# A change to a kernel

A Trainium2 kernel in Tile. Each change is traced through the code before it is run; then its result is given, and at the end why.

## The inputs

From the reference program:

~~~python
D_MODEL = 2048
BATCH = 1
SEQ = 256
DEPTH = 1
D_RNN = 2048
N_RNN_BLOCKS = 8
RNN_BLOCK = D_RNN // N_RNN_BLOCKS
CONV_WIDTH = 4
LRU_C = 8.0
N_Q_HEADS = 32
N_KV_HEADS = 4
HEAD_DIM = 64
Q_GROUP = N_Q_HEADS // N_KV_HEADS
WINDOW = 128
ATTN_BLOCK = 128
ROPE_THETA = 10000.0
D_FF = 4 * D_MODEL
RMS_EPS = 1e-6
NEG_INF = -1e30
IN_SPLITS = (D_RNN, D_RNN, N_Q_HEADS * HEAD_DIM, N_KV_HEADS * HEAD_DIM, N_KV_HEADS * HEAD_DIM, D_MODEL, D_MODEL)
IN_OFFSETS = tuple(int(o) for o in np.cumsum(IN_SPLITS)[:-1])
D_IN = int(sum(IN_SPLITS))
Q_CHUNK = 128
A_CONFIGS = ((128, 1), (512, 4), (2048, 16))
N_A_GROUPS = len(A_CONFIGS)
A_HEADS_PER_GROUP = 4
A_HEADS = N_A_GROUPS * A_HEADS_PER_GROUP
A_BLOCK = 128
B_HEADS = 8
MOBA_BLOCK = 256
MOBA_TOPK = 3
C_KV_HEADS = 3
C_GROUP = 4
C_HEADS = C_KV_HEADS * C_GROUP
CMP_STRIDE = 16
CMP_LEN = 2 * CMP_STRIDE
CMP_HIDDEN = 128
SLC_BLOCK = 64
SLC_TOPN = 16
WIN = 512
FORCE_SCORE = 1e9
N_HEADS = A_HEADS + B_HEADS + C_HEADS
def setup_inputs(seed=0):
    out = dict(first_inputs(seed))
    for name, value in second_inputs(seed + 1).items():
        if name != "x":
            out[name + "_2"] = value
    return out
def setup_inputs(seed=0):
    import zlib
    import numpy as np
    out = dict(_drawn_inputs(seed))
    spreads = {}
    factors = {'b_rg_a': 8.0,
     'b_rg_x': 8.0,
     'attn_sinks': 3.353,
     'norm_attn_2': 4.933,
     'conv_b_2': 6.184,
     'norm_mlp_2': 5.65}
    for name, (base, spread) in spreads.items():
        noise = np.random.default_rng([zlib.crc32(name.encode()), seed]).standard_normal(out[name].shape)
        drawn = base * np.exp(spread * noise) if base else spread * noise
        out[name] = __import__('jax').numpy.asarray(drawn.astype(out[name].dtype))
    for name, factor in factors.items():
        out[name] = (out[name] * factor).astype(out[name].dtype)
    return out
~~~

## The kernel

This version passes the check below. Parts that the changes do not touch are left out, as marked.

~~~python
import math
from contextlib import ExitStack
import numpy as np
import concourse.bass as bass
import concourse.tile as tile
from concourse import mybir
from concourse.masks import make_identity
from concourse._compat import with_exitstack
F32 = mybir.dt.float32
F32R = mybir.dt.float32r
I32 = mybir.dt.int32
AF = mybir.ActivationFunctionType
ALU = mybir.AluOpType
PSUM = bass.MemoryType.PSUM
D, S, P, DH = 2048, 256, 128, 64
EPS = 1e-6
NEG = -1e30
BIG = 3.0e38
A_W, B_W = 2304, 1536
C_BASE = A_W + B_W
FF2 = 5632
A_CONFIGS = ((128, 1), (512, 4), (2048, 16))
FF2_PARTS = (6, 6, 5, 5)
GELU_C = math.sqrt(2.0 / math.pi)
PAIRED = ([(o, k) for k in range(5) for o in range(2)] + [(0, 5), (0, 6), (0, 7), (1, 5), (1, 6), (1, 7)])
MADE_AT = (0, 1, 2, 3, 4, 6, 7, 8)
PC = {}
_n = 0
for _name, _w in (("g_mix_pre", 16), ("g_mix_post", 16), ("g_mlp_pre", 16), ("g_mlp_post", 16),
                  ("g_attn2", 16), ("g_mlp2", 16), ("g_final", 16), ("conv_w", 64), ("conv_b", 16),
                  ("b_rg_a", 16), ("b_rg_x", 16), ("lam", 16), ("conv2_w", 264), ("conv2_b", 88),
                  ("inv_freq", 1), ("sgn", 1)):
    PC[_name] = _n
    _n += _w
NPC = _n
def q_heads(j):
    return (j, 8 + j) if j < 8 else (8 + j, 16 + j)
def ar(a, n):
    return np.arange(a, a + n)
def head_cols(base, heads):
    return np.concatenate([ar(base + h * DH, DH) for h in heads])
def make_plan():
    plan = []
    def group(key, src, cols, kps):
        for kp in kps:
            plan.append((src, [key], 2 * kp, cols))
    def tall(name, src, kts):
        blocks = [((name, m), kt) for m in range(12, 16) for kt in kts]
        for i in range(0, len(blocks), 8):
            plan.append((src, blocks[i:i + 8], None, None))
    def paired(g0, g1, src, cols0, cols1):
        for o, kp in PAIRED:
            group((g0, g1)[o], src, (cols0, cols1)[o], (kp,))
    paired(("yr", 0), ("yr", 1), "w_in", ar(2048, 512), ar(2560, 512))
    for g in range(2, 4):
        group(("yr", g), "w_in", ar(2048 + 512 * g, 512), range(8))
    def around_gates(key, cols, n):
        for kp in range(8):
            group(key, "w_in", cols, (kp,))
            if n >= 0 and kp in (1, 4):
                k = n + (kp == 4)
                plan.append((("w_rg", k), [("rg", k)], 0, ar(0, 512)))
    for g in range(4):
        group(("xr", g), "w_in", ar(512 * g, 512), range(8))
        cols = np.concatenate([head_cols(4096, q_heads(j)) for j in range(4 * g, 4 * g + 4)])
        around_gates(("q", g), cols, 2 * g - 2)
    around_gates(("kv", 0), ar(6144, 512), 6)
    for g in range(4):
        group(("gr", g), "w_in", ar(6656 + 512 * g, 512), range(8))
        group(("pr", g), "w_rnn_proj", ar(512 * g, 512), range(8))
    for g in range(4):
        group(("ga", g), "w_in", ar(8704 + 512 * g, 512), range(8))
        group(("pa", g), "w_attn_proj", ar(512 * g, 512), range(8))
    for g in range(3):
        group(("wo", g), "w_out", ar(512 * g, 512), range(8))
    tall("wo", "w_out", range(16))
    for c in range(4):
        if c == 0:
            paired(("up", 0, 0), ("up", 0, 1), "w_mlp_up", ar(0, 512), ar(512, 512))
        for g in range(2 if c == 0 else 0, 4):
            group(("up", c, g), "w_mlp_up", ar(2048 * c + 512 * g, 512), range(8))
        for g in range(4 if c < 3 else 3):
            group(("dn", c, g), "w_mlp_down", ar(512 * g, 512), range(8 * c, 8 * c + 8))
    tall("dn", "w_mlp_down", range(48, 64))
    qc, kvc = C_BASE, C_BASE + 768
    def kv(i, h):
        return ar(kvc + i * 192 + h * DH, DH)
    c0 = np.concatenate([kv(0, 0), kv(0, 1), kv(0, 2), kv(1, 0), kv(1, 1), kv(1, 2), kv(2, 0), kv(4, 0)])
    c1 = np.concatenate([kv(2, 1), kv(4, 1), kv(2, 2), kv(4, 2), ar(qc, 256)])
    c2 = ar(qc + 256, 512)
    cv = np.concatenate([ar(kvc + 3 * 192, 192), ar(kvc + 5 * 192, 192), ar(kvc + 1152, 36)])
    paired(("c", 0), ("c", 1), "w_in_2", c0, c1)
    group(("c", 2), "w_in_2", c2, range(8))
    group(("cv", 0), "w_in_2", cv, range(8))
    for g in range(3):
        group(("a", g), "w_in_2", ar(768 * g, 512), range(8))
    av = np.concatenate([ar(768 * g + 512, 256) for g in range(3)])
    for g in range(2):
        group(("av", g), "w_in_2", av[384 * g:384 * g + 384], range(8))
    group(("b", 0), "w_in_2", ar(A_W, 512), range(8))
    group(("b", 1), "w_in_2", ar(A_W + 512, 512), range(8))
    group(("bv", 0), "w_in_2", ar(A_W + 1024, 512), range(8))
    for g in range(2):
        group(("wo2", g), "w_out_2", ar(512 * g, 512), (5, 6, 7, 0, 1, 2))
    for g in range(2):
        group(("wo2", g), "w_out_2", ar(512 * g, 512), (3, 4))
    for g in range(2, 4):
        group(("wo2", g), "w_out_2", ar(512 * g, 512), range(8))
    i0 = 0
    for c, n in enumerate(FF2_PARTS):
        for i in range(i0, i0 + n):
            group(("up2", i), "w_up_2", np.concatenate([ar(256 * i, 256), ar(FF2 + 256 * i, 256)]), range(8))
        e = i0 + n
        for g, kps in ((0, range(i0, e - 1)), (1, range(i0, e - 2)), (0, (e - 1,)), (1, (e - 2, e - 1)),
                       (2, range(i0, e)), (3, range(i0, e if c < 3 else i0))):
            group(("dn2", c, g), "w_down_2", ar(512 * g, 512), kps)
        i0 += n
    tall("dn2", "w_down_2", range(2 * (i0 - n), 2 * i0))
    return plan
PLAN = make_plan()
KIND = ["big" if c[3] is None or len(c[3]) == 512 else c[1][0][0] for c in PLAN]
NBIG = KIND.count("big")
SPLIT_AHEAD, RAW_BUFS = 4, 4
NHALF = 60
SLOT_NS = 2600.0
WARM = (9, 6, 6)
SIDE_NS = 500.0
BUDGET = 0.92
class Meter:
    def __init__(self, engine, fixed, rate):
        self.engine, self.fixed, self.rate, self.ns = engine, fixed, rate, 0.0
    def __getattr__(self, name):
        f = getattr(self.engine, name)
        def call(*args, **kw):
            out = kw.get("out", args[0] if args else None)
            n = 1
            for d in out.shape[1:]:
                n *= d
            self.ns += self.fixed + n * self.rate * (2 if name == "tensor_tensor_scan" else 1)
            return f(*args, **kw)
        return call
@with_exitstack
def two_block_kernel(ctx, tc, xT, pos, wbig, wcv, wav, par, sinks, tblT, onehot, tmask, mask1,
                     cmask, cw1, cw2, cpe, out):
    nc = tc.nc
    DVE, ACT, POOL, PE = nc.vector, nc.scalar, nc.gpsimd, nc.tensor
    DVE, ACT = Meter(DVE, 70.0, 1.05), Meter(ACT, 180.0, 0.84)
    const = ctx.enter_context(tc.tile_pool(name="const", bufs=1))
    ring = ctx.enter_context(tc.tile_pool(name="ring", bufs=1))
    halves = ctx.enter_context(tc.tile_pool(name="halves", bufs=NHALF))
    misc = ctx.enter_context(tc.tile_pool(name="misc", bufs=1))
    psum = ctx.enter_context(tc.tile_pool(name="psum", bufs=1, space=PSUM))
    dram = ctx.enter_context(tc.tile_pool(name="dram", bufs=1, space=bass.MemoryType.DRAM))
    ctx.enter_context(tc.manual_schedule())
    uid = [0]
    def nm(s):
        uid[0] += 1
        return f"{s}_{uid[0]}"
    def half(dt=F32, shape=(P, 2, S)):
        return halves.tile(list(shape), dt, tag="half", name=nm("half"))
    def mt(shape, tag, bufs=1, dt=F32):
        return misc.tile(shape, dt, tag=tag, bufs=bufs, name=nm(tag))
    def ps(tag, bufs):
        return psum.tile([P, 512], F32, tag=tag, bufs=bufs, name=nm(tag))
    def b2(ap):
        return ap[:, None, :].to_broadcast([P, 2, S])
    NS = len(PLAN)
    crit, pre, post, work = ([[] for _ in range(NS + 32)] for _ in range(4))
    first, last = {}, {}
    nmat = {}
    for i, (_, blocks, k0, _) in enumerate(PLAN):
        for bl in blocks:
            key = bl if k0 is not None else bl[0]
            first.setdefault(key, i)
            last[key] = i
            nmat[key] = nmat.get(key, 0) + (2 if k0 is not None else 1)
    tall_keys = {bl[0] for _, blocks, k0, _ in PLAN if k0 is None for bl in blocks}
    side, reuse, prev = {}, {}, None
    turns = ([], [])
    for _, blocks, k0, _ in PLAN:
        for bl in blocks:
            key = bl if k0 is not None else bl[0]
            if key not in side:
                side[key] = 1 - side[prev] if prev else 0
                turns[side[key]].extend([key] * (1 if key in tall_keys else 2))
            prev = key
    for turn in turns:
        for key, again in zip(turn, turn[2:] + [None] * 2):
            reuse.setdefault(key, first[again] if again else NS + 31)
    par_t = const.tile([P, NPC], F32, name="par_t")
    pos_i = half(I32, (P, S))
    snk = const.tile([P, 32], F32, name="snk")
    nsnk = const.tile([P, 32], F32, name="nsnk")
    msk1 = const.tile([P, S], F32, name="msk1")
    cmk = const.tile([P, 2, 2, 16], F32, name="cmk")
    ident = const.tile([P, P], F32, name="ident")
    identS = const.tile([P, P], F32, name="identS")
    ones = const.tile([P, 1], F32, name="ones")
    x3 = [mt([P, 3, S], "x3", 2) for _ in range(2)]
    CQ, SQ, CK = (x3[0][:, i, :] for i in range(3))
    SK, nz, rst = (x3[1][:, i, :] for i in range(3))
    hba = const.tile([P, 16], F32, name="hba")
    hbx = const.tile([P, 16], F32, name="hbx")
    c4 = const.tile([P, 16], F32, name="c4")
    nc4 = const.tile([P, 16], F32, name="nc4")
    halfpi = const.tile([P, 1], F32, name="halfpi")
    pads = [const.tile([P, 2, 260], F32, name=f"pad{i}") for i in range(2)]
    u_dram = dram.tile([32, 384], F32, name="u_dram")
    def col(name, i=0):
        c = PC[name] + i
        return par_t[:, c:c + 1]
    x_in = [half() for _ in range(8)]
    NG = PC["conv_w"]
    nc.scalar.dma_start(par_t[:, :NG], par[:, :NG])
    warm = const.tile([P, 1], F32, name="warm")
    DVE.memset(warm, 0.0)
    ACT.activation(warm, warm, AF.Copy)
    raws, highs, splits, srcs = {}, {}, {}, []
    cnt = {"big": 0, "cv": 0, "av": 0}
    for k, c in zip(KIND, PLAN):
        srcs.append((k, cnt[k], 512 if k == "big" else len(c[3])))
        cnt[k] += 1
    def halved(i):
        return (slice(0, 1), slice(1, 2)) if i == 0 else (slice(0, 2),)
    def issue_dma(i):
        if i >= NS:
            return
        k, n, w = srcs[i]
        t = ring.tile([P, 2, 512], F32, tag="raw", bufs=RAW_BUFS, name=nm("raw"))
        ap = {"big": wbig, "cv": wcv, "av": wav}[k][n]
        for a in halved(i):
            nc.sync.dma_start(t[:, a, :w], ap[:, a, :])
        raws[i] = t
    def issue_high(i):
        if i >= NS:
            return
        w = srcs[i][2]
        highs[i] = H = ring.tile([P, 2, 512], F32R, tag="wH", bufs=SPLIT_AHEAD + 1, name=nm("wH"))
        for a in halved(i):
            ACT.activation(H[:, a, :w], raws[i][:, a, :w], AF.Copy)
    def issue_low(i):
        if i >= NS:
            return
        w = srcs[i][2]
        t, H = raws.pop(i), highs.pop(i)
        L = ring.tile([P, 2, 512], F32R, tag="wL", bufs=SPLIT_AHEAD, name=nm("wL"))
        for a in halved(i):
            DVE.tensor_tensor(L[:, a, :w], t[:, a, :w], H[:, a, :w].bitcast(F32), op=ALU.subtract)
        splits[i] = (H, L)
        issue_dma(i + RAW_BUFS)
    for k in range(8):
        nc.sync.dma_start(x_in[k], xT[:, 2 * k:2 * k + 2, :])
        for i in range(2 * k, min(2 * k + 2, RAW_BUFS)):
            issue_dma(i)
    nhigh = nlow = 0
    POOL.memset(ones, 1.0)
    make_identity(nc, ident)
    DVE.tensor_scalar(identS, ident, 9.0 / 64.0, None, op0=ALU.mult)
    POOL.memset(halfpi, math.pi / 2)
    for t in pads:
        POOL.memset(t[:, :, 0:4], 0.0)
    def keep_warm(n):
        t = ps("sc", 2)
        for _ in range(n):
            PE.matmul(t[:, :P], ident, ident, start=True, stop=True)
    keep_warm(WARM[0])
    def split_act(src, H, L, scale=None):
        s = 1.0 if scale is None else scale
        ACT.activation(H, src, AF.Copy, scale=s)
        Hf = H.bitcast(F32)
        if scale is None:
            DVE.tensor_tensor(L, src, Hf, op=ALU.subtract)
        else:
            DVE.scalar_tensor_tensor(L, src, s, Hf, op0=ALU.mult, op1=ALU.subtract)
    class SumSq:
        def __init__(self):
            self.acc = None
            self.tail = []
        def add(self, src, tail=False):
            t = half(shape=src.shape)
            ACT.activation(t, src, AF.Square)
            if tail:
                self.tail.append(t)
            elif self.acc is None:
                self.acc = t
            elif len(src.shape) == 2:
                POOL.tensor_tensor(self.acc[:, 0, :], self.acc[:, 0, :], t, op=ALU.add)
            else:
                POOL.tensor_tensor(self.acc, self.acc, t, op=ALU.add)
        def fold(self):
            POOL.tensor_tensor(self.acc[:, 0, :], self.acc[:, 0, :], self.acc[:, 1, :], op=ALU.add)
        def stats(self):
            self.ps = ps("sc", 2)
            tiles = [self.acc[:, 0, :]] + self.tail
            for i, t in enumerate(tiles):
                for b in range(2):
                    PE.matmul(self.ps[:, b:b + 1], t[:, b * P:(b + 1) * P], ones, start=i == 0 and b == 0,
                              stop=i == len(tiles) - 1, skip_group_check=True)
        def rsqrt(self):
# ... lines 300 to 311 left out
        def bcast(self):
            self.pr = ps("sc", 2)
            for b in range(2):
                PE.matmul(self.pr[:, b * P:(b + 1) * P], self.y[:, b:b + 1].to_broadcast([P, P]), identS,
                          start=True, stop=True)
        def finish(self):
            self.R, self.rT = mt([P, S], "R", 2), mt([P, 2], "rT", 2)
            ACT.activation(self.R, self.pr[:, :S], AF.Copy)
            DVE.tensor_scalar(self.rT, self.y, 9.0 / 64.0, None, op0=ALU.mult)
    def norm_at(s, ss, after=None):
        pre[s].append(ss.fold)
        post[s].append(ss.stats)
        pre[s + 1].append(ss.rsqrt)
        post[s + 1].append(ss.bcast)
        pre[s + 2].insert(0, ss.finish)
        if after:
            pre[s + 2].insert(1, after)
    banks, rhs, done = {}, {}, {}
    moving = {"cv": 420, "av": 384, "bv": 512}
    def product(o, w, x, first_, last_):
        PE.matmul(o, w[0], x[0], start=first_, stop=False, skip_group_check=True)
        PE.matmul(o, w[0], x[1], start=False, stop=False, skip_group_check=True)
        PE.matmul(o, w[1], x[0], start=False, stop=last_, skip_group_check=True)
    def matmuls(i):
        _, blocks, k0, _ = PLAN[i]
        HL = splits.pop(i)
        for n, bl in enumerate(blocks if k0 is None else blocks * 2):
# ... lines 339 to 348 left out
            if k0 is None:
                w = [t.rearrange("p a b -> p (a b)")[:, n * P:(n + 1) * P] for t in HL]
                product(bk[0][:, :S], w, x, f, l)
                continue
            for m in range(0 if kind in moving else (2 if kind == "kv" else 4)):
                product(bk[m // 2][:, (m % 2) * S:(m % 2 + 1) * S], [t[:, n, m * P:(m + 1) * P] for t in HL], x,
                        f and m % 2 == 0, l)
            if kind == "kv" or kind in moving:
                for b in range(2):
                    if kind == "kv":
                        o, wc, st = bk[1][:, b * S:(b + 1) * S], slice(S, 512), f and b == 0
                    else:
                        o, wc, st = bk[b][:, :moving[kind]], slice(0, moving[kind]), f
                    product(o, [t[:, b * P:(b + 1) * P] for t in x], [t[:, n, wc] for t in HL], st, l)
    def on_evac(key, fn, at=None, need=NS + 31, table=None, rest=None):
        def run():
            for b, t in enumerate(banks.pop(key)):
                yield from fn(b, t)
            if rest:
                yield need
                for b in range(2):
                    yield from rest(b)
        s = last[key] + 1 if at is None else at
        if table:
            table[s].append(lambda: [None for _ in run()])
        else:
            work[s].append((min(need, reuse[key]), run))
    def on_work(s, need, run):
        work[s].append((need, run))
    queue = []
    def run_queue(due, until=0.0):
        queue.sort(key=lambda q: q[0])
        while queue and (queue[0][0] <= due or max(DVE.ns, ACT.ns) < until):
            need = next(queue[0][1], StopIteration)
            if need is StopIteration:
                queue.pop(0)
            elif need is not None:
                queue[0][0] = need
                queue.sort(key=lambda q: q[0])
    def view(t):
        return t.rearrange("p (a t) -> p a t", a=2)
# ... lines 390 to 392 left out
    def prod1(k):
        H, L = h1[k]
        for m in range(2):
            split_act(x_in[k][:, m, :], H[:, m, :], L[:, m, :], col("g_mix_pre", 2 * k + m))
        ss1.add(x_in[k])
    for k in range(8):
        crit[MADE_AT[k]].append(lambda k=k: prod1(k))
    def pick(lst):
        return lambda key, kt: (lst[kt // 2][0][:, kt % 2, :], lst[kt // 2][1][:, kt % 2, :])
    for kind in ("yr", "xr", "q", "kv", "gr", "ga"):
        rhs[kind] = pick(h1)
    def setup_pos():
# ... lines 405 to 471 left out
    def t5_build():
        oh = half(shape=(32, 384))
        tb = mt([32, 32], "t5b")
        mk = half(shape=(32, 384))
        nc.sync.dma_start(oh, onehot)
        nc.sync.dma_start(tb, tblT)
        nc.sync.dma_start(mk, tmask)
        return oh, tb, mk
    t5 = {}
    pre[10].append(lambda: t5.update(x=t5_build()))
    def t5_mm():
        oh, tb, mk = t5["x"]
        t5["ps"] = p = ps("sc", 2)
        PE.matmul(p[:32, :384], tb, oh, start=True, stop=True)
    def t5_out():
        oh, tb, mk = t5["x"]
        DVE.tensor_tensor(oh, t5["ps"][:32, :384], mk, op=ALU.add)
        POOL.dma_start(u_dram, oh)
    post[14].append(t5_mm)
    pre[15].append(t5_out)
    def bias_tile(h):
        t = half(shape=(P, S))
        nc.sync.dma_start(t, bass.AP(tensor=u_dram.tensor, offset=u_dram.offset + h * 384,
                                  ap=[[1, P], [1, S]]))
        return t
    gy = {}
    def load_small():
        nc.sync.dma_start(par_t[:, NG:], par[:, NG:])
        nc.sync.dma_start(pos_i, bass.AP(tensor=pos.tensor, offset=pos.offset, ap=[[0, P], [1, S]]))
        nc.sync.dma_start(snk, bass.AP(tensor=sinks.tensor, offset=sinks.offset, ap=[[0, P], [1, 32]]))
        nc.sync.dma_start(msk1, mask1)
        nc.sync.dma_start(cmk, cmask)
    pre[5].append(load_small)
    def gelu_steps(dst, t, tmp):
        ACT.activation(tmp, t, AF.Square)
        yield
        DVE.tensor_scalar(tmp, tmp, 0.044715, 1.0, op0=ALU.mult, op1=ALU.add)
        DVE.tensor_tensor(tmp, tmp, t, op=ALU.mult)
        yield
        ACT.activation(tmp, tmp, AF.Tanh, scale=GELU_C)
        yield
        DVE.scalar_tensor_tensor(dst, tmp, 1.0, t, op0=ALU.add, op1=ALU.mult)
        yield
    def gelu_into(dst, t, tmp):
        for _ in gelu_steps(dst, t, tmp):
            pass
    def ev_yr(g):
        def fn(b, t):
            gy[2 * g + b] = z = half()
            DVE.tensor_tensor(z, view(t), b2(ss1.R), op=ALU.mult)
            yield
        def rest(b):
            z = gy[2 * g + b]
            yield from gelu_steps(z, z, half())
        return fn, rest
# ... lines 527 to 530 left out
    def ev_xr(g):
        def fn(b, t):
            DVE.tensor_tensor(pads[b][:, :, 4:260], view(t), b2(ss1.R), op=ALU.mult)
            yield
        def rest(b):
# ... lines 536 to 546 left out
            H, L = half(F32R), half(F32R)
# ... lines 548 to 556 left out
    def ev_rg(n):
        st = {}
        def fn(b, t):
            th = half()
            bias = hbx if b else hba
            for m in range(2):
                f = 2 * n + m
                ACT.activation(th[:, m, :], view(t)[:, m, :], AF.Tanh, bias=bias[:, f:f + 1], scale=0.5)
                yield
            st[b] = th
            if b == 1:
                xfs.pop(n)
        def lru1():
            a, v = half(), half()
            for m in range(2):
# ... lines 572 to 575 left out
                yield
            sq = st.pop(0)
            ACT.activation(sq, a, AF.Square)
            yield
# ... lines 580 to 583 left out
            yield
            DVE.scalar_tensor_tensor(st[1], st[1], 1.0, xf.pop(n), op0=ALU.add, op1=ALU.mult)
            st["a"], st["v"] = a, v
            yield
        def lru2():
# ... lines 589 to 591 left out
            for m in range(2):
                DVE.tensor_tensor_scan(v[:, m, :], a[:, m, :], ix[:, m, :], 0.0, op0=ALU.mult, op1=ALU.add)
                yield
            g = gy.pop(n)
            DVE.scalar_tensor_tensor(g, v, 0.5, g, op0=ALU.mult, op1=ALU.mult)
            yield
            H, L = half(F32R), half(F32R)
# ... lines 599 to 603 left out
    def lru_pair(n):
        for k in (n, n + 1):
            yield from lru[k][1]()
        for k in (n, n + 1):
            v = lru[k][3]["v"]
            ACT.activation(v, v, AF.Sqrt, scale=0.25)
        yield
        for k in (n, n + 1):
            yield from lru[k][2]()
    for n in range(8):
        lru[n] = ev_rg(n)
        on_evac(("rg", n), lru[n][0], need=last["rg", n] + 2)
        if n % 2:
            on_work(last["rg", n] + 2, min(last["rg", n] + 16, first["pr", 0] + n - 2), lambda n=n: lru_pair(n - 1))
    rhs["pr"] = lambda key, kt: (yrnn[kt // 2][0][:, kt % 2, :], yrnn[kt // 2][1][:, kt % 2, :])
    qT, kT, vA = {}, {}, {}
    def rope(dst, n, t, C, Sn):
        zs, t1 = half(), half()
        z = view(t)
        for q in range(4):
            a, b = 32 * q, 32 * (q ^ 1)
            ACT.activation(zs[a:a + 32], z[b:b + 32], AF.Copy)
            yield
        DVE.tensor_tensor(t1, z, b2(C), op=ALU.mult)
        yield
        DVE.tensor_tensor(zs, zs, b2(Sn), op=ALU.mult)
        yield
        POOL.tensor_tensor(t1, t1, zs, op=ALU.add)
        dst[n] = t1
    def ev_q(g):
        def fn(b, t):
            yield from rope(qT, 2 * g + b, t, CQ, SQ)
        return fn
    for g in range(4):
        on_evac(("q", g), ev_q(g))
    def ev_kv(b, t):
        if b == 0:
            yield from rope(kT, 0, t, CK, SK)
        else:
            vA[0] = v = half()
            for i in range(2):
                DVE.tensor_scalar(v[:, i, :], view(t)[:, i, :], ss1.rT[:, i:i + 1], None, op0=ALU.mult)
                yield
    on_evac(("kv", 0), ev_kv, need=last["kv", 0] + 2)
    def stack(t, o):
        r, n = slice(64 * o, 64 * o + 64), slice(64 - 64 * o, 128 - 64 * o)
        q = half(F32R)
        ACT.activation(q[r], t[r], AF.Copy)
        DVE.tensor_tensor(q[n], t[r], q[r].bitcast(F32), op=ALU.subtract)
        return q
    class Unit:
        def __init__(self, qk, v0, v1, base, T, sink=None, gate=None):
            self.qk, self.v, self.b = qk, (v0, v1), base
            self.T, self.sink, self.gate = T, sink, gate
        def scores(self):
            self.sc = ps("sc", 2)
            qk = self.qk()
            for b in range(2):
                for n, (q, k) in enumerate(qk):
                    PE.matmul(self.sc[:, b * S:(b + 1) * S], q[:, b * P:(b + 1) * P], k, start=n == 0,
                              stop=n == len(qk) - 1, skip_group_check=True)
        def exp(self):
            self.p = half(shape=(P, 388))
            nmx = mt([P, 2], "nmx", 8)
            self.den = mt([P, 2], "den", 8)
            T, p, o = self.T(), self.p, 1
            init = BIG
            if self.sink is not None:
                o = 0
                init = self.sink
                DVE.tensor_copy(p[:, 0:130:129], self.sink.to_broadcast([P, 2]))
            DVE.tensor_tensor_reduce(out=p[:, 1:129], in0=self.sc[:, 0:128], in1=T[:, 127::-1], scale=-1.0,
                                     scalar=init, op0=ALU.add, op1=ALU.min, accum_out=nmx[:, 0:1])
            DVE.tensor_tensor_reduce(out=p[:, 130:386], in0=self.sc[:, S:2 * S], in1=T[:, ::-1], scale=-1.0,
                                     scalar=init, op0=ALU.add, op1=ALU.min, accum_out=nmx[:, 1:2])
            ACT.activation(p[:, o:129], p[:, o:129], AF.Exp, bias=nmx[:, 0:1], scale=-1.0,
                           accum_out=self.den[:, 0:1])
            ACT.activation(p[:, 129 + o:386], p[:, 129 + o:386], AF.Exp, bias=nmx[:, 1:2], scale=-1.0,
                           accum_out=self.den[:, 1:2])
            self.nmx = nmx
        def scale(self, rc=None):
            if rc is None:
                rc = mt([P, 2], "rc", 4)
                DVE.reciprocal(rc, self.den)
                if self.gate is not None:
                    DVE.tensor_tensor(rc, rc, self.gate(), op=ALU.mult)
            p = self.p
            DVE.tensor_scalar(p[:, 1:129], p[:, 1:129], rc[:, 0:1], None, op0=ALU.mult)
            DVE.tensor_scalar(p[:, 130:386], p[:, 130:386], rc[:, 1:2], None, op0=ALU.mult)
        def tr(self):
            self.pt = ps("pt", 1)
            for i, c in enumerate((1, 130, 258)):
                PE.transpose(self.pt[:, i * P:(i + 1) * P], self.p[:, c:c + P], ident)
        def evpt(self):
            self.PT = half(shape=(P, 384))
            ACT.activation(self.PT, self.pt[:, :384], AF.Copy)
        def pv(self, ot, start=True, stop=True):
            r = slice(self.b, self.b + DH)
            v0, v1 = self.v
            PE.matmul(ot[r, 0:256], v0(), self.PT[:, 0:256], start=start, stop=False, skip_group_check=True)
            PE.matmul(ot[r, 128:256], v1(), self.PT[:, 256:384], start=False, stop=stop, skip_group_check=True)
    def duo(s, u0, u1, before=None, ot=None, start=True, stop=True, extra=None, done=None):
        box = ot if ot is not None else {}
        def pv():
            if start:
                box["ot"] = ps("ot", 1)
            for u in (u0, u1):
                u.pv(box["ot"], start, stop and extra is None)
            if extra:
                extra(box["ot"])
        if before:
            pre[s].append(before)
        post[s].append(u0.scores)
        pre[s + 1].append(u0.exp)
        post[s + 1].append(u1.scores)
        pre[s + 2] += [u1.exp, u0.scale]
        post[s + 2].append(u0.tr)
        pre[s + 3] += [u0.evpt, u1.scale]
        post[s + 3].append(u1.tr)
        pre[s + 4].append(u1.evpt)
        post[s + 4].append(pv)
        if done:
            pre[s + 5].append(lambda: done(box["ot"]))
    def store_split(dst, key, slot):
        def fn(ot):
            if key not in dst:
                dst[key] = (half(F32R), half(F32R))
            H, L = dst[key]
            split_act(ot[:, 0:S], H[:, slot, :], L[:, slot, :])
        return fn
    yatt = {}
    sa = first["gr", 0] + 12
    qs1, ks1 = {}, {}
    def pair(q, qm, ks, km, o):
        r = slice(64 * o, 64 * o + 64)
        q = q[:, qm, :]
        return (q, ks[o][:, km, :]), (q[r], ks["L"][r, km, :])
    def qk1(j, o):
        return pair(qs1[j // 2, o], j % 2, ks1, j // 8, o)
    def stack_q1(n):
        t = qT.pop(n)
        for o in range(2):
            qs1[n, o] = stack(t, o)
            yield
    def stack_k1():
        yield from stack_k(ks1, kT.pop(0))
    def stack_k(dst, t):
        L = dst["L"] = half(F32R)
        for o in range(2):
            r, n = slice(64 * o, 64 * o + 64), slice(64 - 64 * o, 128 - 64 * o)
            H = dst[o] = half(F32R)
            ACT.activation(H[r], t[r], AF.Copy)
            yield
            ACT.activation(H[n], t[r], AF.Copy)
            DVE.tensor_tensor(L[r], t[r], H[r].bitcast(F32), op=ALU.subtract)
            yield
    on_work(last["kv", 0] + 2, sa - 1, stack_k1)
    for n in range(8):
        on_work(sa + 8 * n - 8, sa + 8 * n - 1, lambda n=n: stack_q1(n))
    for j in range(16):
        hA, hB = q_heads(j)
        us = []
        for i, h in enumerate((hA, hB)):
            kvh = h // 8
            us.append(Unit(lambda j=j, i=i: qk1(j, i),
                           lambda kvh=kvh: vA[0][:, 0, kvh * DH:(kvh + 1) * DH],
                           lambda kvh=kvh: vA[0][:, 1, kvh * DH:(kvh + 1) * DH],
                           64 * i, lambda: msk1, sink=nsnk[:, h:h + 1]))
        duo(sa + 4 * j, us[0], us[1], done=store_split(yatt, j // 2, j % 2))
    rhs["pa"] = lambda key, kt: (yatt[kt // 2][0][:, kt % 2, :], yatt[kt // 2][1][:, kt % 2, :])
    sg, rr, mix = {}, {}, {}
    def ev_gate(g):
        def fn(b, t):
            z = half()
            DVE.tensor_tensor(z, view(t), b2(ss1.R), op=ALU.mult)
            yield
            ACT.activation(z, z, AF.Tanh, scale=0.5)
            sg[b] = z
            yield
        return fn
    def ev_pr(g):
        def fn(b, t):
            z = sg.pop(b)
            DVE.scalar_tensor_tensor(z, z, 1.0, view(t), op0=ALU.add, op1=ALU.mult)
            rr[2 * g + b] = z
            yield
        return fn
    def ev_pa(g):
        def fn(b, t):
            z = sg.pop(b)
            DVE.scalar_tensor_tensor(z, z, 1.0, view(t), op0=ALU.add, op1=ALU.mult)
            POOL.tensor_tensor(z, z, rr.pop(2 * g + b), op=ALU.add)
            yield
            H, L = half(F32R), half(F32R)
            split_act(z, H, L, 0.5)
            mix[2 * g + b] = (H, L)
            yield
        return fn
    for g in range(4):
        on_evac(("gr", g), ev_gate(g))
        on_evac(("pr", g), ev_pr(g))
        on_evac(("ga", g), ev_gate(g))
        on_evac(("pa", g), ev_pa(g), need=first["wo", 0] + 2 * g)
    rhs["wo"] = lambda key, kt: (mix[kt // 2][0][:, kt % 2, :], mix[kt // 2][1][:, kt % 2, :])
    xres = {}
    def load_x():
        for k in range(8):
            xres[k] = half()
            nc.sync.dma_start(xres[k], xT[:, 2 * k:2 * k + 2, :])
    pre[first["wo", 0] + 2].append(load_x)
    def scaled(ss, src, dst, gain, f, tail=False):
        ss.add(src, tail)
        if len(src.shape) == 2:
            src, dst = src[:, None, :], dst[:, None, :]
        for m in range(src.shape[1]):
            if tail:
                DVE.tensor_scalar(dst[:, m, :], src[:, m, :], col(gain, f + m), None, op0=ALU.mult)
            else:
                yield
                ACT.activation(dst[:, m, :], src[:, m, :], AF.Copy, scale=col(gain, f + m))
        yield
    def post_norm(ss, ys, resid, gnext, ssn, hn, s1):
        def crit_norm():
            ss.stats()
            keep_warm(WARM[1])
            ss.rsqrt()
            ss.bcast()
            keep_warm(WARM[2])
        crit[s1].append(crit_norm)
        def total(k, m=slice(0, 2)):
            y, r = ys[k], ss.pr[:, :S]
            DVE.tensor_tensor(y[:, m, :], y[:, m, :], b2(r) if k else r, op=ALU.mult)
            eng = DVE if k < 2 else POOL
            eng.tensor_tensor(resid[k][:, m, :], resid[k][:, m, :], y[:, m, :], op=ALU.add)
        def prod(k):
            H, L = hn[k] = half(F32R), half(F32R)
            for m in range(2):
                if k == 0:
                    total(k, m)
                split_act(resid[k][:, m, :], H[:, m, :], L[:, m, :], col(gnext, 2 * k + m))
            ys.pop(k)
            if k == 0:
                total(1)
            ssn.add(resid[k])
        for k in range(8):
            if k > 1:
                crit[s1 + MADE_AT[k - 1]].append(lambda k=k: total(k))
            crit[s1 + MADE_AT[k]].append(lambda k=k: prod(k))
    ywo = {}
    ssw = SumSq()
    def ev_wo(g):
        def fn(b, t):
            y = ywo[2 * g + b] = half()
            yield from scaled(ssw, view(t), y, "g_mix_post", 4 * g + 2 * b)
        return fn
    def ev_wo_t(m):
        def fn(b, t):
            if m % 2 == 0:
                ywo[m // 2] = half()
            yield from scaled(ssw, t[:, :S], ywo[m // 2][:, m % 2, :], "g_mix_post", m, m == 15)
            if m == 14:
                ssw.fold()
        return fn
    for g in range(3):
        on_evac(("wo", g), ev_wo(g))
    for m in range(12, 16):
        on_evac(("wo", m), ev_wo_t(m), table=crit if m == 15 else None, need=last["wo", m] + 2)
    ss2 = SumSq()
    h2 = {}
    s1 = first["up", 0, 0]
    post_norm(ssw, ywo, xres, "g_mlp_pre", ss2, h2, s1)
    norm_at(s1 + 11, ss2)
    rhs["up"] = lambda key, kt: (h2[kt // 2][0][:, kt % 2, :], h2[kt // 2][1][:, kt % 2, :])
    ub = {}
    def ev_up(c, g):
        def fn(b, t):
            z = half()
            DVE.scalar_tensor_tensor(z, view(t), 0.0, b2(ss2.R), op0=ALU.max, op1=ALU.mult)
            yield
            H, L = half(F32R), half(F32R)
            ACT.activation(H, z, AF.Square)
            DVE.tensor_tensor(z, z, z, op=ALU.mult)
            yield
            DVE.tensor_tensor(L, z, H.bitcast(F32), op=ALU.subtract)
            ub[c, 2 * g + b] = (H, L)
            yield
        return fn
    for c in range(4):
        for g in range(4):
            on_evac(("up", c, g), ev_up(c, g), need=first["dn", c, 0] + 2 * g - 1)
    rhs["dn"] = lambda key, kt: tuple(ub[kt // 16, kt % 16 // 2][i][:, kt % 2, :] for i in range(2))
    ymlp = {}
    ssm = SumSq()
    def ev_dn(c, g):
        def fn(b, t):
            n = 2 * g + b
            if c == 0:
                ymlp[n] = half()
                ACT.activation(ymlp[n], view(t), AF.Copy)
            else:
                DVE.tensor_tensor(ymlp[n], ymlp[n], view(t), op=ALU.add)
            if c == 3:
                yield from scaled(ssm, ymlp[n], ymlp[n], "g_mlp_post", 2 * n)
            yield
        return fn
    def ev_dn_t(m):
        def fn(b, t):
            y = ymlp[m // 2][:, m % 2, :]
            DVE.tensor_tensor(y, y, t[:, :S], op=ALU.add)
            yield from scaled(ssm, y, y, "g_mlp_post", m, m == 15)
            if m == 14:
                ssm.fold()
        return fn
    for c in range(4):
        for g in range(4 if c < 3 else 3):
            on_evac(("dn", c, g), ev_dn(c, g))
    for m in range(12, 16):
        on_evac(("dn", m), ev_dn_t(m), table=crit if m == 15 else None, need=last["dn", m] + 2)
    ss3 = SumSq()
    h3 = {}
    s2 = first["c", 0]
    post_norm(ssm, ymlp, xres, "g_attn2", ss3, h3, s2)
    RQ = const.tile([P, S], F32, name="RQ")
    rT3h = const.tile([P, 2], F32, name="rT3h")
    def after3():
        DVE.tensor_scalar(RQ, ss3.R, 0.125, None, op0=ALU.mult)
        DVE.tensor_scalar(rT3h, ss3.rT, 0.5, None, op0=ALU.mult)
    norm_at(s2 + 11, ss3, after3)
    for kind in ("c", "cv", "a", "av", "b", "bv"):
        rhs[kind] = lambda key, kt: (h3[kt // 2][0][:, kt % 2, :], h3[kt // 2][1][:, kt % 2, :])
    XC = [None, None]
    w1t = [None, None]
    w2t = {}
    def load_cmp():
        for i in range(2):
            XC[i] = mt([P, 3, S], "x3", 2)
            w1t[i] = [half(shape=(P, 4, P)) for _ in range(4)]
            for q in range(4):
                nc.sync.dma_start(w1t[i][q], cw1[i, :, 4 * q:4 * q + 4, :])
            POOL.memset(XC[i][:, 1:3, 240:256], 0.0)
            nc.sync.dma_start(XC[i][:, 0, 240:256], cpe[i])
        w2t[0] = mt([P, 2, DH], "w2k")
        w2t[1] = mt([P, DH], "w2v")
        for r in range(2):
            nc.sync.dma_start(w2t[0][:, r, :], cw2[0])
        nc.sync.dma_start(w2t[1], cw2[1])
    pre[s2 + 1].append(load_cmp)
    kC, qC, vC, gC = {}, {}, {}, {}
    def ev_x(i, h, z, base):
        DVE.tensor_tensor(XC[i][0:64, h, 0:240], z[base:base + 64, 0:240], ss3.R[0:64, 0:240], op=ALU.mult)
        DVE.tensor_tensor(XC[i][64:128, h, 0:240], z[base:base + 64, 16:256], ss3.R[64:128, 16:256], op=ALU.mult)
    def ev_sw(i, z):
        t = kC[i] = half()
        for br in range(2):
            for o in (0, 64):
                DVE.tensor_tensor(t[o:o + 64, br, :], z[64 * br:64 * br + 64, :], ss3.R[o:o + 64, :], op=ALU.mult)
                yield
    def ev_qs(dst, n, t, R):
        dst[n] = half()
        DVE.tensor_tensor(dst[n], view(t), b2(R), op=ALU.mult)
    def ev_c0(b, t):
        z = view(t)
        if b == 0:
            for a in ((0, 0, z[:, 0, :], 0), (0, 1, z[:, 0, :], 64), (0, 2, z[:, 1, :], 0),
                      (1, 0, z[:, 1, :], 64)):
# ... lines 969 to 976 left out
    def ev_c1(b, t):
        if b == 0:
            yield from ev_sw(1, view(t)[:, 0, :])
            yield from ev_sw(2, view(t)[:, 1, :])
        else:
            yield ev_qs(qC, 0, t, RQ)
    def ev_c2(b, t):
        yield ev_qs(qC, 1 + b, t, RQ)
    def ev_cv(b, t):
        if b == 0:
            gC[0] = mt([P, 2, 36], "gC")
        vC[b] = half(shape=(P, 384))
        ACT.activation(vC[b], t[:, 0:384], AF.Copy, scale=ss3.rT[:, b:b + 1])
        ACT.activation(gC[0][:, b, :], t[:, 384:420], AF.Tanh, scale=rT3h[:, b:b + 1])
        if b == 1:
            DVE.tensor_scalar(gC[0], gC[0], 0.5, 0.5, op0=ALU.mult, op1=ALU.add)
        yield
# ... lines 994 to 998 left out
    def cmp_hidden(i):
        p = cmp["h", i] = ps("sc", 2)
        for l in range(16):
            PE.matmul(p[:, 0:48].rearrange("p (h n) -> p h n", h=3), w1t[i][l // 4][:, l % 4, :],
                      XC[i][:, :, l:l + 241:16], start=l == 0, stop=l == 15)
    def cmp_gelu(i):
        p = cmp.pop(("h", i))
        bias = mt([P, 1], "cb", 2)
        DVE.tensor_copy(bias, p[:, 15:16])
# ... lines 1008 to 1021 left out
    def cmp_kv_mm():
        p = cmp["kv"] = ps("sc", 2)
        PE.matmul(p[:, 0:48], w2t[0].rearrange("p a d -> p (a d)"), cmp["hk"].rearrange("p h n -> p (h n)"),
                  start=True, stop=True)
        for h in range(3):
            PE.matmul(p[:, 64 + 64 * h:128 + 64 * h], cmp["hv"][:, h].rearrange("p a n -> p (a n)"), w2t[1],
                      start=True, stop=True)
    def cmp_kv_ev():
        kc, vc = mt([P, 3, 2, 16], "kc"), mt([P, 3, DH], "vc")
        DVE.memset(kc, 0.0)
        k = cmp["kv"][:, 0:48].rearrange("p (h n) -> p h n", h=3)
        for o in range(2):
            DVE.tensor_copy(kc[64 * o:64 * o + 64, :, o, :], k[64 * o:64 * o + 64])
        DVE.tensor_copy(vc, cmp["kv"][:, 64:256].rearrange("p (h d) -> p h d", h=3))
        cmp["k"], cmp["v"] = kc, vc
    def cmp_scores():
        p = cmp["s"] = ps("sc", 2)
        for qb in range(2):
            for j in range(6):
                c = (qb * 6 + j) * 32
                PE.matmul(p[:, c:c + 32], qC[j // 2][:, j % 2, qb * P:(qb + 1) * P],
                          cmp["k"][:, j // 2].rearrange("p a n -> p (a n)"), start=True, stop=True)
# ... lines 1044 to 1072 left out
    def cmp_tr(kvh):
        p = cmp["t", kvh] = ps("sc", 2)
        for qb in range(2):
            PE.transpose(p[:, qb * P:(qb + 1) * P],
                         cmp["p"][qb][:, 4 * kvh:4 * kvh + 4, :].rearrange("p h n -> p (h n)"), ident)
    def cmp_tr_ev(kvh):
        t = half(shape=(P, S))
        ACT.activation(t, cmp.pop(("t", kvh))[:, :S], AF.Copy)
        cmp["pT", kvh] = t
    b = last["c", 0] + 3
# ... lines 1083 to 1096 left out
    def stack_c(n):
        t, q = kC.pop(n), qC.pop(n)
        H, L = ksC[n] = half(F32R), half(F32R)
        split_act(t, H, L)
        yield
        for o in range(2):
            qsC[n, o] = stack(q, o)
            yield
# ... lines 1105 to 1119 left out
            def fetch(bt=bt, i=i):
                for o in range(2):
                    bt[o] = bias_tile(20 + 2 * i + o)
            def extra(ot, i=i):
                for o in range(2):
                    h = 2 * i + o
                    r, kr = slice(64 * o, 64 * o + 64), slice(32 * (h % 4), 32 * (h % 4) + 32)
                    PE.matmul(ot[r, 0:S], cmp["v"][kr, h // 4, :], cmp["pT", h // 4][kr, :],
                              start=False, stop=True, skip_group_check=True,
                              tile_position=(32 * (h % 4), 64 * o))
# ... lines 1130 to 1135 left out
    def ev_a(g):
        def fn(b, t):
            yield ev_qs((qA, kA)[b], g, t, (RQ, ss3.R)[b])
        return fn
    def ev_av(g):
        def fn(b, t):
            vAm[b, g] = half(shape=(P, 384))
            ACT.activation(vAm[b, g], t[:, 0:384], AF.Copy, scale=ss3.rT[:, b:b + 1])
            yield
        return fn
# ... lines 1146 to 1150 left out
    def stack_qk(qs, ks, q, k, n):
        t = q.pop(n)
        for o in range(2):
            qs[n, o] = stack(t, o)
            yield
        ks[n] = {}
        yield from stack_k(ks[n], k.pop(n))
    def qkA(g, jp, o):
        return pair(qsA[g, o], jp, ksA[g], jp, o)
# ... lines 1160 to 1168 left out
        def fetch(o, g):
            bt[o, g] = bias_tile(4 * g + 2 * jp + o)
# ... lines 1171 to 1200 left out
            def pv(u0=u0, u1=u1, box=box):
                box["ot"] = ps("ot", 1)
                u0.pv(box["ot"])
                u1.pv(box["ot"])
# ... lines 1205 to 1217 left out
    def ev_b(i):
        def fn(b, t):
            yield ev_qs((qB, kB)[i], b, t, (RQ, ss3.R)[i])
        return fn
    def ev_bv(b, t):
        vB[b] = half(shape=(P, 512))
        ACT.activation(vB[b], t, AF.Copy, scale=ss3.rT[:, b:b + 1])
        yield
# ... lines 1226 to 1228 left out
    def qkB(i, o):
        return pair(qsB[i // 2, o], i % 2, ksB[i // 2], i % 2, o)
# ... lines 1231 to 1240 left out
        def fetch(bt=bt, i=i):
            for o in range(2):
                bt[o] = bias_tile(12 + 2 * i + o)
# ... lines 1244 to 1248 left out
    def ev_wo2(g):
        def fn(b, t):
            n = 2 * g + b
            DVE.tensor_tensor(xres[n], xres[n], view(t), op=ALU.add)
            yield
            H, L = half(F32R), half(F32R)
            for m in range(2):
                split_act(xres[n][:, m, :], H[:, m, :], L[:, m, :], col("g_mlp2", 2 * n + m))
                yield
            h4[n] = (H, L)
            ss4.add(xres[n])
            yield
# ... lines 1261 to 1267 left out
    def ev_up2(i):
        st = {}
        def fn(b, t):
            DVE.tensor_tensor(pads[b][:, :, 4:260], view(t), b2(ss4.R), op=ALU.mult)
            yield
        def rest(b):
# ... lines 1274 to 1284 left out
            if b == 1:
# ... lines 1286 to 1289 left out
                H, L = half(F32R), half(F32R)
# ... lines 1291 to 1294 left out
    for i in range(22):
# ... lines 1296 to 1298 left out
        fn, rest = ev_up2(i)
        on_evac(("up2", i), fn, at=None if i else s3 + 9, rest=rest,
                need=min(need - 1, last["up2", min(i + 1, 21)] if i < 21 else NS))
    rhs["dn2"] = lambda key, kt: (f2[kt // 2][0][:, kt % 2, :], f2[kt // 2][1][:, kt % 2, :])
    ssf = SumSq()
    xg = {}
    def ev_dn2(c, g):
        def fn(b, t):
            n = 2 * g + b
            DVE.tensor_tensor(xres[n], xres[n], view(t), op=ALU.add)
            if c == 3:
                xg[n] = half()
                yield from scaled(ssf, xres[n], xg[n], "g_final", 2 * n)
            yield
        return fn
    def ev_dn2_t(m):
        def fn(b, t):
            x = xres[m // 2][:, m % 2, :]
            if m % 2 == 0:
                xg[m // 2] = half()
            DVE.tensor_tensor(x, x, t[:, :S], op=ALU.add)
            yield from scaled(ssf, x, xg[m // 2][:, m % 2, :], "g_final", m, m == 15)
            if m == 14:
                ssf.fold()
        return fn
# ... lines 1324 to 1328 left out
    def ahead(i):
        return min(SPLIT_AHEAD, i // 2)
# ... lines 1331 to 1363 left out
    for k in range(8):
        for m in (slice(0, 1), slice(1, 2)) if k == 0 else (slice(0, 2),):
            y = xg[k][:, m, :]
            DVE.tensor_tensor(y, y, ssf.pr[:, None, :S].to_broadcast(list(y.shape)), op=ALU.mult)
            (nc.sync if k % 2 else nc.scalar).dma_start(out[:, 2 * k + m.start:2 * k + m.stop, :], y)
def _bucket():
    n = np.arange(0, 256)
    nf = np.maximum(n, 1).astype(np.float32)
    large = 16 + (np.log(nf / np.float32(16)) / np.float32(math.log(2048 / 16)) * np.float32(16)).astype(np.int32)
    return np.where(n < 16, n, np.minimum(large, 31))
# ... lines 1374 to 1397 left out
def _feat(a):
    return np.asarray(a, np.float32).reshape(-1, 128).T
def _arrange(inp):
    A = {k: np.asarray(v) for k, v in inp.items()}
    rows = np.concatenate([head_cols(0, q_heads(j)) for j in range(16)])
    W = {
        "w_in": A["w_in"][0], "w_rnn_proj": A["w_rnn_proj"][0], "w_attn_proj": A["w_attn_proj"][0][rows],
        "w_out": A["w_out"][0], "w_mlp_up": A["w_mlp_up"][0], "w_mlp_down": A["w_mlp_down"][0],
        "w_in_2": A["w_in_2"][0], "w_out_2": A["w_out_2"][0], "w_up_2": A["w_up_2"][0],
# ... lines 1407 to 1413 left out
    cnt = {"big": 0, "cv": 0, "av": 0}
    for k, (src, blocks, k0, cols) in zip(KIND, PLAN):
        if k0 is None:
            for n, ((_, m), kt) in enumerate(blocks):
# ... lines 1418 to 1421 left out
        blk = W[src][k0 * 128:(k0 + 2) * 128]
        c0 = int(cols[0])
        if (np.diff(cols) == 1).all():
            blk = blk[:, c0:c0 + len(cols)]
        else:
            blk = blk[:, cols]
        {"big": wbig, "cv": wcv, "av": wav}[k][cnt[k]] = blk.reshape(2, 128, -1).transpose(1, 0, 2)
        cnt[k] += 1
    par = np.zeros((128, NPC), np.float32)
    def put(name, a):
        f = _feat(a)
        par[:, PC[name]:PC[name] + f.shape[1]] = f
# ... lines 1434 to 1448 left out
    par[:, PC["inv_freq"]] = np.tile(freq, 4)
    par[:, PC["sgn"]] = np.tile(np.repeat(np.array([-1.0, 1.0], np.float32), 32), 2)
# ... lines 1451 to 1463 left out
def kernel(**inputs):
# ... lines 1465 to 1468 left out
    for name, a in _arrange(inputs).items():
        arrays[f"in_{name}_dram"] = a
        args.append(nc.dram_tensor(f"in_{name}_dram", a.shape, mybir.dt.from_np(a.dtype), kind="ExternalInput").ap())
    args.append(nc.dram_tensor("out_0_dram", (128, 16, 256), F32, kind="ExternalOutput").ap())
# ... lines 1473 to 1478 left out
~~~

## The check

Each version is built for the chip and then run in the instruction-level simulator with its race detector on. The run must end, and the outputs must be finite and agree with the reference within bounds. A version can fail by a data race, a semaphore race, a deadlock, NaN or inf, wrong values, a read of memory that it has not written, or a refusal by the build. The simulator fills memory that was never written with NaN and refuses most reads of bytes that still belong to an earlier tile. Tile gives a tile its slot at its first write; tiles of one tag take their slots in the order in which the code first writes them, while other ready work may be reordered; a deadlock over slots is found when the kernel is built.

## Change 1, to the kernel above

~~~diff
--- before.py
+++ after.py
@@ -54,20 +54,22 @@
     paired(("yr", 0), ("yr", 1), "w_in", ar(2048, 512), ar(2560, 512))
     for g in range(2, 4):
         group(("yr", g), "w_in", ar(2048 + 512 * g, 512), range(8))
-    def around_gates(key, cols, n):
+    def around_gates(key, cols, n, at=(1, 4)):
         for kp in range(8):
             group(key, "w_in", cols, (kp,))
-            if n >= 0 and kp in (1, 4):
-                k = n + (kp == 4)
+            if n >= 0 and kp in at:
+                k = n + at.index(kp)
                 plan.append((("w_rg", k), [("rg", k)], 0, ar(0, 512)))
     for g in range(4):
         group(("xr", g), "w_in", ar(512 * g, 512), range(8))
         cols = np.concatenate([head_cols(4096, q_heads(j)) for j in range(4 * g, 4 * g + 4)])
         around_gates(("q", g), cols, 2 * g - 2)
-    around_gates(("kv", 0), ar(6144, 512), 6)
-    for g in range(4):
-        group(("gr", g), "w_in", ar(6656 + 512 * g, 512), range(8))
-        group(("pr", g), "w_rnn_proj", ar(512 * g, 512), range(8))
+    around_gates(("kv", 0), ar(6144, 512), 6, (3, 6))
+    for gs in ((0, 1), (2, 3)):
+        for g in gs:
+            group(("gr", g), "w_in", ar(6656 + 512 * g, 512), range(8))
+        for g in gs:
+            group(("pr", g), "w_rnn_proj", ar(512 * g, 512), range(8))
     for g in range(4):
         group(("ga", g), "w_in", ar(8704 + 512 * g, 512), range(8))
         group(("pa", g), "w_attn_proj", ar(512 * g, 512), range(8))
@@ -121,7 +123,7 @@
 KIND = ["big" if c[3] is None or len(c[3]) == 512 else c[1][0][0] for c in PLAN]
 NBIG = KIND.count("big")
 SPLIT_AHEAD, RAW_BUFS = 4, 4
-NHALF = 60
+NHALF = 62
 SLOT_NS = 2600.0
 WARM = (9, 6, 6)
 SIDE_NS = 500.0
@@ -778,19 +780,19 @@
             DVE.tensor_tensor(z, view(t), b2(ss1.R), op=ALU.mult)
             yield
             ACT.activation(z, z, AF.Tanh, scale=0.5)
-            sg[b] = z
+            sg[2 * g + b] = z
             yield
         return fn
     def ev_pr(g):
         def fn(b, t):
-            z = sg.pop(b)
+            z = sg.pop(2 * g + b)
             DVE.scalar_tensor_tensor(z, z, 1.0, view(t), op0=ALU.add, op1=ALU.mult)
             rr[2 * g + b] = z
             yield
         return fn
     def ev_pa(g):
         def fn(b, t):
-            z = sg.pop(b)
+            z = sg.pop(2 * g + b)
             DVE.scalar_tensor_tensor(z, z, 1.0, view(t), op0=ALU.add, op1=ALU.mult)
             POOL.tensor_tensor(z, z, rr.pop(2 * g + b), op=ALU.add)
             yield
~~~

### Trace

1. The hunks, in order.
- `make_plan`, gates: `around_gates` takes `at`. The `kv` call passes `(3, 6)`, so chunks `("rg", 6)` and `("rg", 7)` move later among the `kv` chunks. Touched: PLAN order, `first`, `last`, `reuse`, the order of `wbig`.
- `make_plan`, gr/pr: order gr0 pr0 gr1 pr1 ... becomes gr0 gr1 pr0 pr1 gr2 gr3 pr2 pr3. Same tables, and `side`.
- `NHALF` 60 to 62: tag `half` gains two slots of 2 x 256 x 4 = 2048 bytes.
- `ev_gate`, `ev_pr`, `ev_pa`: `sg` is keyed by `2 * g + b` instead of `b`.

2. Gate positions. For q calls `at` is (1, 4), so `k = n + at.index(kp)` gives n at kp 1 and n+1 at kp 4, as `n + (kp == 4)` did. With n = -2 nothing is added. For kv, n = 6: kp 3 gives 6, kp 6 gives 7. Let G be the first gr0 chunk. The kv run is now kp0..3 at G-10..G-7, rg6 at G-6, kp4..6 at G-5..G-3, rg7 at G-2, kp7 at G-1. Every kp from 0 to 7 and every rg from 0 to 7 appears once. The total is ten chunks as before, so G does not move.

3. Do the weights follow the new order? `_arrange` fills with `zip(KIND, PLAN)` and its own `cnt`, and `srcs` counts through the same pair. All moved chunks have 512 columns and are "big", so `NBIG` is unchanged and index n names the same chunk on both sides. This closes.

4. Banks by side. `side[key] = 1 - side[prev]`, with `prev` the preceding block's key. Say kv is on side s. rg6 follows kv: 1-s. rg7 follows kv: 1-s. gr0 follows kv (kp7): 1-s. gr1 s, pr0 1-s, pr1 s, gr2 1-s, gr3 s, pr2 1-s, pr3 s, ga0 1-s, pa0 s. Each key here takes two turns, so `turn[2:]` names the next key of that side.
 `reuse`: kv by gr1 (G+8), rg6 by rg7 (G-2), rg7 by gr0 (G), gr0 by pr0 (G+16), gr1 by pr1 (G+24), pr3 by pa0 (G+72). No live bank is shared by two keys.

5. Does the shorter gap rg7 to gr0 break anything? Formerly rg7 ran at G-4. Now it ends at G-2; its evacuation enters `work[G-1]` with need `min(last + 2, reuse)` = min(G, G) = G. `run_queue` drains every entry with `queue[0][0] <= due`, so it is drained by due = G. Before the change the need was likewise last+2. The evacuation reads rg7's own banks and writes `th`; it needs no matmul of gr0, so if PE must hold gr0's first write until those reads end, no cycle follows from it. The loop that calls `run_queue` is left out, so its place beside `matmuls` is not visible. The need is by construction `reuse[key]` for any tight key, which is the deadline the queue is written to honour.

6. Does `lru_pair(6)` find its inputs? It enters at `last["rg", 7] + 2` = G with need min(G+14, pr0 first + 5 = G+21) = G+14. rg7's evacuation has need G and sorts before it; the `yield` of None leaves it at the head, so it completes and sets `st[0]`, `st[1]` first. rg6's need G-4 is earlier still. `gy.pop(6)` and `gy.pop(7)` come from yr, long past.

7. Is yrnn made before pr reads it? pr0 now begins at G+16, eight later. Chunk kp reads `yrnn[kp]`. The last pair has need G+14, and pair (4, 5) has need last rg5 + 16 = G-14+16 = G+2. All precede G+16. This loosens the old limit.

8. `sg` keys. With the old key gr1 would overwrite gr0's pending tile; now gr0 writes 0, 1 and gr1 writes 2, 3. pr0 pops 0, 1 and pr1 pops 2, 3. Middle: gr2 and gr3 write 4..7, pr2 and pr3 pop them. Later ga0 writes 0, 1 again, popped by pa0. Could a pr pop precede its gr write? gr0 need is G+16 and pr0 enters at G+24. gr1 need is G+24; pr1 enters at G+32. gr2 need G+48, pr2 enters G+56; gr3 need G+56, pr3 enters G+64. No. `rr` holds 2g+b from pr to pa; pr3 has need G+72, and pa3 comes much later. Closed.

9. Slot pressure, the one real cost. Is a cycle over `half` possible? Between gr and pr there are now four gate tiles rather than two. `ev_pr` works in place, so a tile passes from `sg` to `rr`. At about G+55: h1 holds 16, yrnn 16 (pr3 has not begun to free it), ks1 and vA 4, yatt pairs n = 0..4 hold 10 (pair n is first written at G+17+8n), qT and stacked q about 4, unit p and PT about 4. That is 54. Formerly rr held 6, total 60. Now rr 4 plus sg 4 make 8, total 62. That is exactly the enlarged `NHALF`, so the growth of two matches the peak's growth of two. From G+56 each pr3 chunk ends the use of one yrnn pair, while yatt adds one pair per eight steps, so the peak falls. gr3's two tiles no longer arrive in that later interval.

10. The earlier interval. rg6 and rg7 are two chunks later, so their operand tiles live two chunks longer. Around G-2: h1 16, qT 8, rope temporaries up to 3, gy 4 and yrnn 8, conv results and their splits about 8, gate tiles and a, v about 8: near 55. Near G+18: h1 16, yrnn 16, sg 4, q and k about 13, yatt 2, units 4: about 55. Both lie under 62. ev_xr, lru1 and lru2 are partly left out, so these counts are approximate.

11. Does a slot wait reach back into its own queue? A `half` write waits for the release by readers already earlier in the order at these counts; only a count above 62 would make a wait on later work. Step 9 gives equality with estimated q and unit counts, so a small risk stays.

12. Space. Halves 62 x 2 = 124 KiB; raw 16, wH 20, wL 16 KiB: 176 KiB. Printed const tiles come to about 10 KiB, x3 6 and R 2. That is about 194 of the roughly 208 KiB usable that the Trainium skill's SBUF page gives, before the remaining misc tiles (kc, vc, w2, gC and some left out). The full total cannot be formed; growth is 4 KiB.

13. Attention schedule. `sa = first["gr", 0] + 12` = G+12, unchanged. yatt pair 7 is done at sa+65 = G+77, and pa0's chunk 7 is at G+79, since the gr/pr region is still 64 chunks. `stack_k1` has need sa-1 = G+11 and enters at last kv + 2 = G+1; kv's evacuation has need G+1. This closes.

14. Weighing. No instruction gets a new kind of operand; only order, keys and one pool size alter. Every moved reader finds its bytes written under its name. The riskiest accesses are gr0's first write to the bank rg7 just left, closed by `work[s].append((min(need, reuse[key]), run))`, and the slot peak, met by `NHALF = 62`. What remains is a deadlock over slots if the estimate is low, and less likely a space refusal. The forecast is that the version passes.

Verdict before the run: it passes the check (chance of passing: 80 in 100).

### Result

The version passed the check.

## Why change 1 passed

A near version deadlocked:

~~~text
DeadlockException: Deadlock detected!
Tile half_923_6477 (needed by I-6480, InstTensorCopy from kernel.py::142) is waiting for a slot of tag 'half' of pool 'halves' (bufs=60); all of that tag's slots are held by half_17_141, half_18_142, half_19_143, half_20_144, half_21_145, half_22_146, half_23_147, half_24_148, half_25_149, half_26_150, half_27_151, half_28_152, half_29_153, half_30_154, half_31_155, half_32_156, half_359_2748, half_360_2749, half_372_2850, half_373_2851, half_451_3458, half_452_3459, half_459_3524, half_460_3525, half_506_3830, half_544_4149, half_550_4186, half_551_4187, half_552_4194, half_553_4195, half_565 [cut]
[cut]
~~~

From that version to this one:

~~~diff
--- before.py
+++ after.py
@@ -124,5 +124,5 @@
 NBIG = KIND.count("big")
 SPLIT_AHEAD, RAW_BUFS = 4, 4
-NHALF = 60
+NHALF = 62
 SLOT_NS = 2600.0
 WARM = (9, 6, 6)
~~~

The place most likely to break is the supply of `half` slots. With `gr0 gr1 pr0 pr1` ordering, up to four gate tiles wait in `sg`, where two waited before. By the trace's recount near G+55, h1 16, yrnn 16, ks1 and vA 4, yatt 10, queries 4 and unit tiles 4 make 54. Then `rr` 4 plus `sg` 4 give 62; the old order had `rr` 6 and 60. The query and unit counts are estimates.

`NHALF = 62` covers this. The near version differs only in `NHALF = 60`, and Tile refused it: `half_923_6477` waits on tag 'half' (bufs=60), all slots held. The visible holders include half_17 to half_32, sixteen tiles, likely h1. The waiter's first write is an `InstTensorCopy`; among printed lines only `DVE.tensor_copy(p[:, 0:130:129], ...)` in `exp` first-writes a half tile that way, so it is likely a first-block attention unit. The rest of the list is cut.

The deciding rule comes from the message and the stated slot rule: a tile takes its slot at first write, and its wait must not depend on work ordered after it. The re-keyed `sg[2 * g + b]` keeps gr1 from replacing gr0's pending tiles.

On a chip. No chip run of this version is shown, and a pass in the simulator leaves that open.

The trace in hindsight. The forecast was right. Step 9 decided it: it counted 62 tiles against `NHALF = 62` and tied the growth of two to the two added gate tiles. The near version's deadlock at 60 agrees with that count, and the pass settles step 11's doubt about equality, and step 12's about space, as far as build and simulator go. Step 5 rested on the left-out loop that calls `run_queue`; step 10 rested on left-out parts of ev_xr, lru1 and lru2; in step 9 the query and unit tiles were estimates.

To carry over. When chunks are reordered so that more results wait for their partners, count the pool tiles live together at the fullest point and compare that with the tag's `bufs`, and check that keys of pending tiles stay distinct.
